# A change to a kernel

A Trainium2 kernel in Tile. Each change is traced through the code before it is run; then its result is given, and at the end why.

## The inputs

From the reference program:

~~~python
D_MODEL = 2048
BATCH = 1
SEQ = 256
DEPTH = 1
CONV_WIDTH = D_MODEL
CONV_K = 3
HEAD_DIM = 128
DILATED_PATTERNS = ((128, 1), (512, 4), (2048, 16))
N_GROUPS = 3
HEADS_PER_GROUP = 8
N_HEADS = N_GROUPS * HEADS_PER_GROUP
ATTN_WIDTH = N_HEADS * HEAD_DIM
ATTN_OUT_WIDTH = HEADS_PER_GROUP * HEAD_DIM
ROT_DIM = HEAD_DIM // 4
ROPE_THETA = 500000.0
BLOCK = 128
D_FF = 5632
FFN_CONV_K = 3
EPS = 1e-6
IN_COLS = 3 * CONV_WIDTH + 3 * ATTN_WIDTH + 2 * D_MODEL
kernel_name = "hybrid_shortconv_dilated_attn_convffn"
_drawn_inputs = setup_inputs
def setup_inputs(seed: int = 0) -> dict:
    key = jax.random.key(seed)
    ks = jax.random.split(key, 16)
    f32 = jnp.float32
    def normal(k, shape, fan_in):
        return jax.random.normal(k, shape, f32) * (fan_in ** -0.5)
    def gain(k, shape):
        return 1.0 + 0.01 * jax.random.normal(k, shape, f32)
    x = jax.random.normal(ks[0], (BATCH, SEQ, D_MODEL), f32)
    offset = jax.random.randint(ks[1], (BATCH, 1), 0, 1024, dtype=jnp.int32)
    positions = offset + jnp.arange(SEQ, dtype=jnp.int32)[None, :]
    return {
        "x": x,
        "positions": positions,
        "mix_norm": gain(ks[2], (DEPTH, D_MODEL)),
        "w_in": normal(ks[3], (DEPTH, D_MODEL, IN_COLS), D_MODEL),
        "conv_mix_w": normal(ks[4], (DEPTH, CONV_K, CONV_WIDTH), CONV_K),
        "w_conv_out": normal(ks[5], (DEPTH, CONV_WIDTH, D_MODEL), CONV_WIDTH),
        "q_norm": gain(ks[6], (DEPTH, HEAD_DIM)),
        "k_norm": gain(ks[7], (DEPTH, HEAD_DIM)),
        "w_attn_out": normal(ks[8], (DEPTH, ATTN_OUT_WIDTH, D_MODEL), ATTN_OUT_WIDTH),
        "w_merge_out": normal(ks[9], (DEPTH, D_MODEL, D_MODEL), D_MODEL),
        "ffn_norm": gain(ks[10], (DEPTH, D_MODEL)),
        "w_up": normal(ks[11], (DEPTH, D_MODEL, 2 * D_FF), D_MODEL),
        "ffn_conv_w": normal(ks[12], (DEPTH, FFN_CONV_K, 2 * D_FF), FFN_CONV_K),
        "w_down": normal(ks[13], (DEPTH, D_FF, D_MODEL), D_FF),
    }
def setup_inputs(seed=0):
    import zlib
    import numpy as np
    out = dict(_drawn_inputs(seed))
    spreads = {}
    factors = {'mix_norm': 5.826, 'q_norm': 8.0, 'k_norm': 8.0, 'ffn_norm': 8.0}
    for name, (base, spread) in spreads.items():
        noise = np.random.default_rng([zlib.crc32(name.encode()), seed]).standard_normal(out[name].shape)
        drawn = base * np.exp(spread * noise) if base else spread * noise
        out[name] = __import__('jax').numpy.asarray(drawn.astype(out[name].dtype))
    for name, factor in factors.items():
        out[name] = (out[name] * factor).astype(out[name].dtype)
    return out
~~~

## The kernel

This version passes the check below.

~~~python
import math
from contextlib import ExitStack
import numpy as np
import concourse.bass as bass
import concourse.tile as tile
from concourse import mybir
from concourse.masks import make_identity
from concourse._compat import with_exitstack
F32 = mybir.dt.float32
F32R = mybir.dt.float32r
I32 = mybir.dt.int32
AF = mybir.ActivationFunctionType
ALU = mybir.AluOpType
AX = mybir.AxisListType
P = 128
D = 2048
S = 256
NT = S // P
KT = D // P
HD = 128
SLOTS = 8
GROUPS = 3
DILATIONS = (1, 4, 16)
SPAN = 128
ATTN_W = GROUPS * SLOTS * HD
FF = 5632
CW = 512
FW = 256
NF = FW // P
ROT = 32
HALF_ROT = 16
THETA = 500000.0
EPS = 1e-6
SCALE = HD ** -0.5
NEG = -3.0e38
COL_CB, COL_CC, COL_CX = 0, D, 2 * D
COL_Q = 3 * D
COL_K = COL_Q + ATTN_W
COL_V = COL_K + ATTN_W
COL_GC = COL_V + ATTN_W
COL_GA = COL_GC + D
K4_BUFS = 24
K2_BUFS = 18
RAW_BUFS = 6
WARM = 12
SPLIT_BUFS = 3
LOAD_AHEAD = 6
SPLIT_AHEAD = 2
def _round_bits(v, bits):
    m, e = math.frexp(v)
    return math.ldexp(round(m * 2 ** bits), e - bits)
@with_exitstack
def hybrid_block(ctx: ExitStack, tc: tile.TileContext, x, positions, mix_norm, w_in, conv_mix_w,
                 w_conv_out, q_norm, k_norm, w_attn_out, w_merge_out, ffn_norm, w_up, ffn_conv_w,
                 w_down, out):
    nc = tc.nc
    PS = bass.MemoryType.PSUM
    cpool = ctx.enter_context(tc.tile_pool(name="consts", bufs=1))
    wpool = ctx.enter_context(tc.tile_pool(name="weights", bufs=1))
    kpool = ctx.enter_context(tc.tile_pool(name="work", bufs=K4_BUFS))
    spool = ctx.enter_context(tc.tile_pool(name="small", bufs=2))
    ps_mm = ctx.enter_context(tc.tile_pool(name="ps_mm", bufs=2, space=PS))
    ps_sc = ctx.enter_context(tc.tile_pool(name="ps_sc", bufs=1, space=PS))
    ps_one = ctx.enter_context(tc.tile_pool(name="ps_one", bufs=2, space=PS))
    def k4(name, dtype=F32):
        return kpool.tile([P, 4 * S], dtype, tag="k4", name=name)
    def k2(name, dtype=F32):
        return kpool.tile([P, 2 * S], dtype, tag="k2", name=name, bufs=K2_BUFS)
    def bank(name):
        return ps_one.tile([P, 512], F32, tag="one", name=name)
    chunks = []
    raws, splits = {}, {}
    issued = {"load": 0, "split": 0}
    def load_to(n):
        while issued["load"] < min(n, len(chunks)):
            i = issued["load"]
            w, r0, kc, c0, cw = chunks[i]
            raws[i] = wpool.tile([P, kc, cw], F32, tag="raw", name="raw", bufs=RAW_BUFS)
            nc.sync.dma_start(raws[i], w[r0:r0 + kc * P, c0:c0 + cw].rearrange("(k p) n -> p k n", p=P))
            issued["load"] += 1
    def split_to(n):
        while issued["split"] < min(n, len(chunks)):
            i = issued["split"]
            load_to(i + 1)
            raw = raws.pop(i)
            hi = wpool.tile(list(raw.shape), F32R, tag="whi", name="whi", bufs=SPLIT_BUFS)
            lo = wpool.tile(list(raw.shape), F32R, tag="wlo", name="wlo", bufs=SPLIT_BUFS)
            nc.scalar.activation(hi, raw, AF.Copy)
            nc.vector.tensor_tensor(lo, raw, hi.bitcast(F32), op=ALU.subtract)
            splits[i] = (hi, lo)
            issued["split"] += 1
    side = []
    def after(n, fn):
        side.append((cur["chunk"] + n, len(side), fn))
    cur = {"chunk": 0}
    def pump():
        while True:
            due = sorted(t for t in side if t[0] <= cur["chunk"])
            if not due:
                return
            side.remove(due[0])
            due[0][2]()
    def flush_side():
        while side:
            t = min(side)
            side.remove(t)
            t[2]()
    blocks = []
    def block(w, c0, r0, kts, mode, src, evac, name):
        kc, cw = (4, FW) if mode == "F" else (2, CW)
        blocks.append((kts, kc, mode, src, evac, name))
        for k in range(0, kts, kc):
            chunks.append((w, r0 + k * P, kc, c0, cw))
    def run_blocks():
        i = 0
        for bi, (kts, kc, mode, src, evac, name) in enumerate(blocks):
            ps = ps_mm.tile([P, 2, 512], F32, tag="mm", name="ps_" + name)
            for k in range(0, kts, kc):
                cur["chunk"] = i
                load_to(i + LOAD_AHEAD)
                split_to(i + SPLIT_AHEAD)
                hi, lo = splits.pop(i)
                end = k + kc >= kts
                order = [(j, m) for j in range(kc) for m in range(2)]
                if end and bi == len(blocks) - 1:
                    order.sort(key=lambda jm: jm[1])
                for j, m in order:
                    kt = k + j
                    xs = src(kt)
                    first, last = kt == 0, kt == kts - 1
                    if mode == "F":
                        w_ = slice(m * P, (m + 1) * P)
                        nc.tensor.matmul(ps[:, m, :], hi[:, j, w_], xs, start=first, stop=False)
                        nc.tensor.matmul(ps[:, m, :S], lo[:, j, w_], xs[:, :S], start=False, stop=last)
                    else:
                        sh, sl = xs[:, m * P:(m + 1) * P], xs[:, S + m * P:S + (m + 1) * P]
                        nc.tensor.matmul(ps[:, m, :], sh, hi[:, j, :], start=first, stop=False)
                        nc.tensor.matmul(ps[:, m, :], sh, lo[:, j, :], start=False, stop=False)
                        nc.tensor.matmul(ps[:, m, :], sl, hi[:, j, :], start=False, stop=last)
                i += 1
                if end:
                    evac(ps)
                pump()
    ident = cpool.tile([P, P], F32, name="ident")
    make_identity(nc, ident)
    ones = cpool.tile([P, P], F32, name="ones")
    nc.vector.memset(ones, 1.0)
    warm = ps_sc.tile([P, 4, S], F32, tag="sc", name="warm")
    for i in range(WARM):
        nc.tensor.matmul(warm[:, 0, :P], ones, ones, start=True, stop=True)
    x_v = x.rearrange("b (t p) d -> p (b t) d", p=P)
    def load_x(c, name):
        v = k4(name).rearrange("p (t n) -> p t n", t=NT)
        nc.sync.dma_start(v, x_v[:, :, c * CW:(c + 1) * CW])
        return v
    prow = cpool.tile([P, P], F32, name="prow")
    nc.scalar.dma_start(prow[0:16, :], mix_norm.rearrange("l (c p) -> (l c) p", p=P))
    fcw = cpool.tile([88, 3, P], F32, name="fcw")
    gq = cpool.tile([P, HD], F32, name="gq")
    gk = cpool.tile([P, HD], F32, name="gk")
    pos = cpool.tile([P, NT], I32, name="pos")
    cols = cpool.tile([P, 80], F32, name="cols")
    fconv = cpool.tile([P, 3, 88], F32, name="fconv")
    def first_gains():
        tp = bank("tp")
        nc.tensor.transpose(tp[:, :16], prow[0:16, :], ident[0:16, 0:16])
        nc.vector.tensor_copy(cols[:, 0:16], tp[:, :16])
    prow2 = cpool.tile([64, P], F32, name="prow2")
    def late_params():
        nc.sync.dma_start(prow2[0:16, :], ffn_norm.rearrange("l (c p) -> (l c) p", p=P))
        nc.sync.dma_start(prow2[16:64, :], conv_mix_w.rearrange("l k (c p) -> (l k c) p", p=P))
        nc.sync.dma_start(fcw, ffn_conv_w.rearrange("l k (c p) -> c (l k) p", p=P))
        nc.sync.dma_start(gq, q_norm.to_broadcast([P, HD]))
        nc.sync.dma_start(gk, k_norm.to_broadcast([P, HD]))
        nc.sync.dma_start(pos, positions.rearrange("b (t p) -> p (b t)", p=P))
    def late_cols():
        tq = bank("tp")
        for k in range(3):
            nc.tensor.transpose(tq[:, k * 88:(k + 1) * 88], fcw[:, k, :], ident[0:88, 0:88])
        nc.tensor.transpose(tq[:, 264:328], prow2, ident[0:64, 0:64])
        nc.vector.tensor_copy(fconv.rearrange("p k c -> p (k c)"), tq[:, :264])
        nc.vector.tensor_copy(cols[:, 16:80], tq[:, 264:328])
    def row_squares(xs, ssq, c):
        junk = k2("junk")
        for t in range(NT):
            nc.scalar.activation(junk, xs[:, t, :], AF.Square, accum_out=ssq[:, t, c:c + 1])
    def parts(t_):
        return t_.rearrange("p (k h s) -> p k h s", k=2, h=2)
    def transposed(xs, c, half, gain0, store, name):
        i = 2 * c + half
        store[i] = k4(name, F32R)
        pv = parts(store[i])
        tp_ = bank("tp")
        for k in range(2):
            for t in range(NT):
                kk = 2 * half + k
                nc.tensor.transpose(tp_[:, k * S + t * P:k * S + (t + 1) * P],
                                    xs[:, t, kk * P:(kk + 1) * P], ident)
        for k in range(2):
            g = cols[:, gain0 + 2 * i + k:gain0 + 2 * i + k + 1]
            src = tp_[:, k * S:(k + 1) * S]
            nc.scalar.activation(pv[:, k, 0, :], src, AF.Copy, scale=g)
            nc.vector.scalar_tensor_tensor(pv[:, k, 1, :], src, g, pv.bitcast(F32)[:, k, 0, :],
                                           op0=ALU.mult, op1=ALU.subtract)
    def rms_rows(ssq, name):
        r = cpool.tile([P, NT], F32, name=name)
        rb = cpool.tile([P, S], F32, name=name + "b")
        nc.vector.tensor_reduce(r, ssq, axis=AX.X, op=ALU.add)
        nc.vector.tensor_scalar(r, r, 1.0 / D, EPS, op0=ALU.mult, op1=ALU.add)
        nc.scalar.activation(r, r, AF.Sqrt)
        nc.vector.reciprocal(r, r)
        return r, rb
    def rms_bcast(r, rb):
        dg = spool.tile([P, NT, P], F32, tag="dg", name="dg", bufs=1)
        for t in range(NT):
            nc.vector.tensor_scalar(dg[:, t, :], ident, r[:, t:t + 1], None, op0=ALU.mult)
        tp_ = bank("tp")
        nc.tensor.matmul(tp_[:, :S], ones, dg.rearrange("p t q -> p (t q)"), start=True, stop=True)
        nc.vector.tensor_copy(rb, tp_[:, :S])
    def v2(t_):
        return t_.rearrange("p (f s) -> p f s", f=NF)
    def bc(rb):
        return rb[:, None, :].to_broadcast([P, NF, S])
    def fsum(ps, name):
        a, u = k2(name + "a"), k2(name)
        nc.scalar.activation(v2(a), ps[:, :, S:], AF.Copy)
        nc.vector.tensor_tensor(v2(u), ps[:, :, :S], v2(a), op=ALU.add)
        return u
    def split2(t_, name):
        p4 = k4(name, F32R)
        pv = parts(p4)
        nc.scalar.activation(pv[:, :, 0, :], v2(t_), AF.Copy)
        nc.vector.tensor_tensor(pv[:, :, 1, :], v2(t_), pv.bitcast(F32)[:, :, 0, :], op=ALU.subtract)
        return p4
    def dwconv(u, tap, name):
        y = k2(name)
        uv, yv = v2(u), v2(y)
        for f in range(NF):
            nc.scalar.activation(yv[:, f, :], uv[:, f, :], AF.Copy, scale=tap(2, f))
            nc.vector.scalar_tensor_tensor(yv[:, f, 1:], uv[:, f, :S - 1], tap(1, f), yv[:, f, 1:],
                                           op0=ALU.mult, op1=ALU.add)
            nc.vector.scalar_tensor_tensor(yv[:, f, 2:], uv[:, f, :S - 2], tap(0, f), yv[:, f, 2:],
                                           op0=ALU.mult, op1=ALU.add)
        return y
    def src_of(store, b0=0):
        def src(kt):
            c, k = divmod(kt, 2)
            return store[b0 + c][:, k * 512:(k + 1) * 512]
        return src
    X = [None] * 8
    x_src = src_of(X)
    cy, m1 = [None] * 8, [None] * 8
    keep = {}
    def ev_cc(nb):
        def evac(ps):
            u = fsum(ps, "cc")
            nc.vector.tensor_tensor(v2(u), v2(u), bc(rb1), op=ALU.mult)
            keep["cc"] = u
        return evac
    def ev_cx(nb):
        def evac(ps):
            u = fsum(ps, "cx")
            nc.vector.tensor_tensor(v2(u), v2(u), bc(rb1), op=ALU.mult)
            nc.vector.tensor_tensor(u, u, keep.pop("cc"), op=ALU.mult)
            c = 32 + 2 * nb
            keep["y"] = dwconv(u, lambda k, f: cols[:, c + k * 16 + f:c + k * 16 + f + 1], "cy")
        return evac
    def ev_cb(nb):
        def evac(ps):
            z = fsum(ps, "cb")
            nc.vector.tensor_tensor(v2(z), v2(z), bc(rb1), op=ALU.mult)
            nc.vector.tensor_tensor(z, z, keep.pop("y"), op=ALU.mult)
            cy[nb] = split2(z, "conv")
        return evac
    def ev_gate(store, nb):
        def evac(ps):
            g = fsum(ps, "gate")
            nc.vector.tensor_tensor(v2(g), v2(g), bc(rb1), op=ALU.mult)
            nc.scalar.activation(g, g, AF.Sigmoid)
            store[nb] = g
        return evac
    gconv, gattn = [None] * 8, [None] * 8
    def ev_conv_out(nb):
        def evac(ps):
            m1[nb] = fsum(ps, "m1")
            nc.vector.tensor_tensor(m1[nb], m1[nb], gconv[nb], op=ALU.mult)
        return evac
    rot = {}
    def rope_tables():
        n = NT * HALF_ROT
        inv = [float(np.float32(THETA ** (-i * (2.0 / ROT)))) for i in range(HALF_ROT)]
        def t(name):
            return spool.tile([P, n], F32, tag=name, name=name, bufs=1)
        posf = cpool.tile([P, NT], F32, name="posf")
        nc.vector.tensor_copy(posf, pos)
        freq = cpool.tile([P, HALF_ROT], F32, name="freq")
        for i in range(HALF_ROT):
            nc.vector.memset(freq[:, i:i + 1], inv[i])
        ang = t("ang")
        for q in range(NT):
            nc.vector.tensor_scalar(ang[:, q * HALF_ROT:(q + 1) * HALF_ROT], freq, posf[:, q:q + 1],
                                    None, op0=ALU.mult)
        MAGIC = 1.5 * 2.0 ** 23
        TWO_PI = 2.0 * math.pi
        def nearest(dst, src, unit):
            nc.vector.tensor_scalar(dst, src, MAGIC * unit, None, op0=ALU.add)
            nc.vector.tensor_scalar(dst, dst, -MAGIC * unit, None, op0=ALU.add)
        def axpy(dst, a, c, b):
            nc.vector.scalar_tensor_tensor(dst, a, c, b, op0=ALU.mult, op1=ALU.add)
        tmp, turns, part = t("tmp"), t("turns"), t("part")
        nc.vector.memset(turns, 0.0)
        for unit in (2.0 ** 20, 2.0 ** 9):
            nearest(part, ang, unit)
            axpy(ang, part, -1.0, ang)
            nc.vector.tensor_scalar(part, part, 1.0 / unit, None, op0=ALU.mult)
            frac = math.fmod(unit / TWO_PI, 1.0)
            frac -= round(frac)
            big = round(frac * 2.0 ** 12) / 2.0 ** 12
            t2 = t("t2")
            nc.vector.tensor_scalar(t2, part, big, None, op0=ALU.mult)
            nearest(tmp, t2, 1.0)
            axpy(t2, tmp, -1.0, t2)
            axpy(t2, part, frac - big, t2)
            nc.vector.tensor_tensor(turns, turns, t2, op=ALU.add)
        c1 = _round_bits(TWO_PI, 12)
        c2 = _round_bits(TWO_PI - c1, 12)
        c3 = TWO_PI - c1 - c2
        def wrap(a):
            nc.vector.tensor_scalar(tmp, a, 1.0 / TWO_PI, None, op0=ALU.mult)
            nearest(tmp, tmp, 1.0)
            for c in (c1, c2, c3):
                axpy(a, tmp, -c, a)
        wrap(ang)
        axpy(ang, turns, TWO_PI, ang)
        wrap(ang)
        nc.vector.tensor_scalar(ang, ang, 3.1415925, -3.1415925, op0=ALU.min, op1=ALU.max)
        sin, hs = t("sin"), t("hs")
        nc.scalar.activation(sin, ang, AF.Sin)
        nc.scalar.activation(hs, ang, AF.Sin, scale=0.5)
        cosd = cpool.tile([P, NT, 2, HALF_ROT], F32, name="cosd")
        sind = cpool.tile([P, NT, 2, HALF_ROT], F32, name="sind")
        nc.vector.tensor_tensor(hs, hs, hs, op=ALU.mult)
        sv, hv = (a.rearrange("p (t i) -> p t i", t=NT) for a in (sin, hs))
        for h in range(2):
            nc.vector.tensor_scalar(cosd[:, :, h, :], hv, -2.0, 1.0, op0=ALU.mult, op1=ALU.add)
            nc.vector.tensor_scalar(sind[:, :, h, :], sv, (-1.0, 1.0)[h], None, op0=ALU.mult)
        rot["cos"], rot["sin"] = cosd, sind
    masks = []
    def make_masks():
        for t in range(NT):
            n = (t + 1) * P
            m = cpool.tile([P, GROUPS, n], F32, name=f"mask{t}")
            d = spool.tile([P, n], I32, tag="maskd", name="maskd", bufs=1)
            nc.gpsimd.iota(d, pattern=[[-1, n]], base=t * P, channel_multiplier=1)
            for g, dil in enumerate(DILATIONS):
                if dil == 1:
                    nc.gpsimd.memset(m[:, g, :], 0.0)
                    nc.gpsimd.affine_select(m[:, g, :], m[:, g, :], pattern=[[1, n]], base=SPAN - t * P,
                                            channel_multiplier=-1, compare_op=ALU.is_ge, fill=NEG)
                else:
                    e = spool.tile([P, n], I32, tag="maske", name="maske", bufs=1)
                    nc.vector.tensor_scalar(e, d, dil - 1, None, op0=ALU.bitwise_and)
                    nc.vector.tensor_scalar(m[:, g, :], e, 0.0, NEG, op0=ALU.not_equal, op1=ALU.mult)
                nc.gpsimd.affine_select(m[:, g, :], m[:, g, :], pattern=[[-1, n]], base=t * P,
                                        channel_multiplier=1, compare_op=ALU.is_ge, fill=NEG)
            masks.append(m)
    qT, kT, vS = {}, {}, {}
    att = [None] * 4
    def ev_qk(store, gain, g, name):
        def evac(ps):
            qs = k4(name + "s")
            q3 = qs.rearrange("p (t n) -> p t n", t=NT)
            for t in range(NT):
                nc.scalar.activation(q3[:, t, :], ps[:, t, :], AF.Copy, scale=r1[:, t:t + 1])
            sq = k4(name + "q")
            nc.scalar.activation(sq, qs, AF.Square)
            rs = spool.tile([P, NT * 4], F32, tag="rs", name="rs")
            nc.vector.tensor_reduce(rs, sq.rearrange("p (h d) -> p h d", d=HD), axis=AX.X, op=ALU.add)
            nc.vector.tensor_scalar(rs, rs, 1.0 / HD, EPS, op0=ALU.mult, op1=ALU.add)
            nc.scalar.activation(rs, rs, AF.Sqrt)
            nc.vector.reciprocal(rs, rs)
            qh = qs.rearrange("p (h d) -> p h d", d=HD)
            nc.vector.tensor_tensor(qh, qh, rs[:, :, None].to_broadcast([P, NT * 4, HD]), op=ALU.mult)
            nc.vector.tensor_tensor(qh, qh, gain[:, None, :].to_broadcast([P, NT * 4, HD]), op=ALU.mult)
            q4 = qs.rearrange("p (t h d) -> p t h d", t=NT, d=HD)
            sv = sq[:, :NT * 4 * ROT].rearrange("p (t h d) -> p t h d", t=NT, d=ROT)
            av = sq[:, 512:512 + NT * 4 * ROT].rearrange("p (t h d) -> p t h d", t=NT, d=ROT)
            cb = rot["cos"].rearrange("p t a i -> p t (a i)")[:, :, None, :].to_broadcast([P, NT, 4, ROT])
            for a, b in ((0, 1), (1, 0)):
                sb = rot["sin"][:, :, a, :][:, :, None, :].to_broadcast([P, NT, 4, HALF_ROT])
                nc.vector.tensor_tensor(sv[:, :, :, a * HALF_ROT:(a + 1) * HALF_ROT],
                                        q4[:, :, :, b * HALF_ROT:(b + 1) * HALF_ROT], sb, op=ALU.mult)
            nc.vector.tensor_tensor(av, q4[:, :, :, :ROT], cb, op=ALU.mult)
            nc.vector.tensor_tensor(q4[:, :, :, :ROT], av, sv, op=ALU.add)
            def turn(h2):
                if h2 == 0:
                    store[g] = k4(name + "T").rearrange("p (h s) -> p h s", h=4)
                tp_ = bank("tp")
                for h in range(2):
                    for t in range(NT):
                        nc.tensor.transpose(tp_[:, h * S + t * P:h * S + (t + 1) * P],
                                            q4[:, t, 2 * h2 + h, :], ident)
                nc.scalar.copy(store[g][:, 2 * h2:2 * h2 + 2, :].rearrange("p h s -> p (h s)"), tp_)
            for h2 in range(2):
                after(2 + h2, lambda h2=h2: turn(h2))
        return evac
    def ev_v(g):
        def evac(ps):
            vS[g] = k4("v").rearrange("p (t n) -> p t n", t=NT)
            for t in range(NT):
                nc.scalar.activation(vS[g][:, t, :], ps[:, t, :], AF.Copy, scale=r1[:, t:t + 1])
        return evac
    def attend(half, s, t, ctxt):
        n = (t + 1) * P
        def scores():
            if s % 2 == 0 and t == 0:
                att[half * 2 + s // 2] = k4("att", F32R)
            sc = ps_sc.tile([P, 4, S], F32, tag="sc", name="sc")
            for g in range(GROUPS):
                nc.tensor.matmul(sc[:, g, :n], qT[g][:, s, t * P:(t + 1) * P], kT[g][:, s, :n],
                                 start=True, stop=True)
            sm = spool.tile([P, GROUPS, n], F32, tag=f"sm{t}", name="sm", bufs=1)
            mx = spool.tile([P, 4], F32, tag="mx", name="mx")
            nc.vector.tensor_tensor(sm, sc[:, :GROUPS, :n], masks[t], op=ALU.add)
            nc.vector.tensor_reduce(mx[:, 0:1], sm, axis=AX.XY, op=ALU.max)
            nc.vector.tensor_scalar(mx[:, 1:2], mx[:, 0:1], -SCALE, None, op0=ALU.mult)
            nc.scalar.activation(sm, sm, AF.Exp, bias=mx[:, 1:2], scale=SCALE, accum_out=mx[:, 2:3])
            nc.vector.reciprocal(mx[:, 3:4], mx[:, 2:3])
            nc.vector.tensor_scalar(sm, sm, mx[:, 3:4], None, op0=ALU.mult)
            ctxt["sm"] = sm
        def values():
            sm = ctxt["sm"]
            nb = GROUPS * (t + 1)
            pT = spool.tile([P, nb, P], F32, tag=f"pT{t}", name="pT", bufs=1)
            blocks_ = [(g, kb) for g in range(GROUPS) for kb in range(t + 1)]
            for b0 in range(0, nb, 3):
                tp_ = bank("tp")
                for i, (g, kb) in enumerate(blocks_[b0:b0 + 3]):
                    nc.tensor.transpose(tp_[:, i * P:(i + 1) * P], sm[:, g, kb * P:(kb + 1) * P], ident)
                eng = nc.vector.tensor_copy if b0 else nc.scalar.copy
                eng(pT[:, b0:b0 + 3, :].rearrange("p b q -> p (b q)"), tp_[:, :3 * P])
            pv = bank("pv")
            for i, (g, kb) in enumerate(blocks_):
                nc.tensor.matmul(pv[:, :P], vS[g][:, kb, s * HD:(s + 1) * HD], pT[:, i, :],
                                 start=i == 0, stop=i == nb - 1)
            av = parts(att[half * 2 + s // 2])
            o = slice(t * P, (t + 1) * P)
            nc.scalar.activation(av[:, s % 2, 0, o], pv[:, :P], AF.Copy)
            nc.vector.tensor_tensor(av[:, s % 2, 1, o], pv[:, :P], av.bitcast(F32)[:, s % 2, 0, o],
                                    op=ALU.subtract)
        return scores, values
    def ev_attention(half, evac0):
        def evac(ps):
            evac0(ps)
            n = 1
            for s in range(4):
                for t in range(NT):
                    sc, va = attend(half, s, t, {})
                    after(n, sc)
                    after(n + 3, va)
                    n += 1
        return evac
    mg = [None] * 8
    def ev_attn_out(nb):
        def evac(ps):
            z = fsum(ps, "mz")
            nc.vector.tensor_tensor(z, z, gattn[nb], op=ALU.mult)
            nc.vector.tensor_tensor(z, z, m1[nb], op=ALU.add)
            mg[nb] = split2(z, "mg")
        return evac
    x2, H2 = [None] * 4, [None] * 8
    ssq2 = cpool.tile([P, NT, 4], F32, name="ssq2")
    norm2 = {}
    def ev_merge(nb):
        def evac(ps):
            x2[nb] = load_x(nb, "x2")
            nc.vector.tensor_tensor(x2[nb], ps, x2[nb], op=ALU.add)
            for half in range(2):
                after(half, lambda half=half: transposed(x2[nb], nb, half, 16, H2, "h2"))
            row_squares(x2[nb], ssq2, nb)
            if nb == 3:
                norm2["r"], norm2["rb"] = rms_rows(ssq2, "r2")
                after(3, lambda: rms_bcast(norm2["r"], norm2["rb"]))
        return evac
    act = {}
    def ev_up(b, is_val):
        def evac(ps):
            u = fsum(ps, "up")
            nc.vector.tensor_tensor(v2(u), v2(u), bc(norm2["rb"]), op=ALU.mult)
            c = b * 2 + (44 if is_val else 0)
            y = dwconv(u, lambda k, f: fconv[:, k, c + f:c + f + 1], "upc")
            if is_val:
                nc.vector.tensor_tensor(y, y, keep.pop("silu"), op=ALU.mult)
                act[b] = split2(y, "act")
            else:
                nc.scalar.activation(y, y, AF.Silu)
                keep["silu"] = y
        return evac
    out_v = out.rearrange("b (t p) d -> p (b t) d", p=P)
    def ev_down(nb, last):
        def evac(ps):
            if not last:
                nc.vector.tensor_tensor(x2[nb], ps, x2[nb], op=ALU.add)
                return
            for t in range(NT):
                nc.vector.tensor_tensor(x2[nb][:, t], ps[:, t], x2[nb][:, t], op=ALU.add)
                nc.sync.dma_start(out_v[:, t, nb * CW:(nb + 1) * CW], x2[nb][:, t])
        return evac
    W_in, W_co, W_ao, W_mo, W_up, W_dn = (w[0] for w in (w_in, w_conv_out, w_attn_out, w_merge_out, w_up, w_down))
    for nb in range(8):
        block(W_in, COL_CC + nb * FW, 0, KT, "F", x_src, ev_cc(nb), "cc")
        block(W_in, COL_CX + nb * FW, 0, KT, "F", x_src, ev_cx(nb), "cx")
        block(W_in, COL_CB + nb * FW, 0, KT, "F", x_src, ev_cb(nb), "cb")
    cy_src = src_of(cy)
    for nb in range(8):
        block(W_in, COL_GC + nb * FW, 0, KT, "F", x_src, ev_gate(gconv, nb), "gc")
        block(W_co, nb * FW, 0, KT, "F", cy_src, ev_conv_out(nb), "co")
    for half in range(2):
        for g in range(GROUPS):
            c = (g * SLOTS + half * 4) * HD
            block(W_in, COL_Q + c, 0, KT, "T", x_src, ev_qk(qT, gq, g, "q"), "q")
            block(W_in, COL_K + c, 0, KT, "T", x_src, ev_qk(kT, gk, g, "k"), "k")
        for g in range(GROUPS):
            c = (g * SLOTS + half * 4) * HD
            ev = ev_v(g)
            if g == GROUPS - 1:
                ev = ev_attention(half, ev)
            block(W_in, COL_V + c, 0, KT, "T", x_src, ev, "v")
        for nb in range(4 * half, 4 * half + 4):
            block(W_in, COL_GA + nb * FW, 0, KT, "F", x_src, ev_gate(gattn, nb), "ga")
    at_src = src_of(att)
    for nb in range(8):
        block(W_ao, nb * FW, 0, SLOTS, "F", at_src, ev_attn_out(nb), "ao")
    m_src = src_of(mg)
    for nb in range(4):
        block(W_mo, nb * CW, 0, KT, "T", m_src, ev_merge(nb), "mo")
    h_src = src_of(H2)
    NB = FF // FW
    for b0, b1 in ((0, NB // 2), (NB // 2, NB)):
        for b in range(b0, b1):
            block(W_up, b * FW, 0, KT, "F", h_src, ev_up(b, False), "ug")
            block(W_up, FF + b * FW, 0, KT, "F", h_src, ev_up(b, True), "uv")
        a_src = src_of(act, b0)
        for nb in range(4):
            block(W_dn, nb * CW, b0 * FW, 2 * (b1 - b0), "T", a_src, ev_down(nb, b1 == NB), "dn")
    ssq1 = cpool.tile([P, NT, 4], F32, name="ssq1")
    xt = []
    for c in range(4):
        xt.append(load_x(c, "x"))
        load_to(c + 1)
    late_params()
    first_gains()
    r1 = rb1 = None
    def start_x(c):
        for half in range(2):
            transposed(xt[c], c, half, 0, X, "xT")
    def rms_first():
        nonlocal r1, rb1
        r1, rb1 = rms_rows(ssq1, "r1")
    start_x(0)
    for c in range(1, 4):
        after(c - 1, lambda c=c: start_x(c))
    for c in range(4):
        after(2, lambda c=c: row_squares(xt[c], ssq1, c))
    rms_at = [rms_first, lambda: rms_bcast(r1, rb1), late_cols, rope_tables, make_masks]
    for n, fn in zip((2, 2, 4, 30, 40), rms_at):
        after(n, fn)
    run_blocks()
    flush_side()
_INS = ["x", "positions", "mix_norm", "w_in", "conv_mix_w", "w_conv_out", "q_norm", "k_norm",
        "w_attn_out", "w_merge_out", "ffn_norm", "w_up", "ffn_conv_w", "w_down"]
def kernel(**inputs):
    import concourse.bacc as _bacc
    from concourse.bass_utils import run_bass_kernel_spmd as _run
    nc = _bacc.Bacc("TRN2", target_bir_lowering=False, num_devices=1)
    arrays, args = {}, []
    for name in _INS:
        a = np.ascontiguousarray(inputs[name])
        arrays[f"in_{name}"] = a
        args.append(nc.dram_tensor(f"in_{name}", a.shape, mybir.dt.from_np(a.dtype), kind="ExternalInput").ap())
    o = nc.dram_tensor("out_0", (1, S, D), F32, kind="ExternalOutput").ap()
    with tile.TileContext(nc) as tc:
        hybrid_block(tc, *args, o)
    r = _run(nc, [arrays], core_ids=[0])
    return r.results[0]["out_0"]
~~~

## The check

Each version is built for the chip and then run in the instruction-level simulator with its race detector on. The run must end, and the outputs must be finite and agree with the reference within bounds. A version can fail by a data race, a semaphore race, a deadlock, NaN or inf, wrong values, a read of memory that it has not written, or a refusal by the build. The simulator fills memory that was never written with NaN and refuses most reads of bytes that still belong to an earlier tile. Tile gives a tile its slot at its first write; tiles of one tag take their slots in the order in which the code first writes them, while other ready work may be reordered; a deadlock over slots is found when the kernel is built.

## Change 1, to the kernel above

~~~diff
--- before.py
+++ after.py
@@ -42,7 +42,7 @@
 K4_BUFS = 24
 K2_BUFS = 18
 RAW_BUFS = 6
-WARM = 12
+WARM = 7
 SPLIT_BUFS = 3
 LOAD_AHEAD = 6
 SPLIT_AHEAD = 2
@@ -85,14 +85,16 @@
             raw = raws.pop(i)
             hi = wpool.tile(list(raw.shape), F32R, tag="whi", name="whi", bufs=SPLIT_BUFS)
             lo = wpool.tile(list(raw.shape), F32R, tag="wlo", name="wlo", bufs=SPLIT_BUFS)
-            nc.scalar.activation(hi, raw, AF.Copy)
-            nc.vector.tensor_tensor(lo, raw, hi.bitcast(F32), op=ALU.subtract)
+            last["act"] = nc.scalar.activation(hi, raw, AF.Copy)
+            last["dve"] = nc.vector.tensor_tensor(lo, raw, hi.bitcast(F32), op=ALU.subtract)
             splits[i] = (hi, lo)
             issued["split"] += 1
+    last = {}
     side = []
     def after(n, fn):
-        side.append((cur["chunk"] + n, len(side), fn))
-    cur = {"chunk": 0}
+        cur["n"] += 1
+        side.append((cur["chunk"] + n, cur["n"], fn))
+    cur = {"chunk": 0, "n": 0}
     def pump():
         while True:
             due = sorted(t for t in side if t[0] <= cur["chunk"])
@@ -100,47 +102,60 @@
                 return
             side.remove(due[0])
             due[0][2]()
+    def behind(fn):
+        def run():
+            with tc.issue_after(last["act"].ins), tc.issue_after(last["dve"].ins):
+                fn()
+        return run
     def flush_side():
         while side:
             t = min(side)
             side.remove(t)
             t[2]()
-    blocks = []
-    def block(w, c0, r0, kts, mode, src, evac, name):
-        kc, cw = (4, FW) if mode == "F" else (2, CW)
-        blocks.append((kts, kc, mode, src, evac, name))
+    blocks, steps = [], []
+    def block(w, c0, r0, kts, mode, src, evac, name, kc=None):
+        full, cw = (4, FW) if mode == "F" else (2, CW)
+        kc = kc or full
+        b = {"kts": kts, "mode": mode, "src": src, "evac": evac, "name": name}
+        blocks.append(b)
         for k in range(0, kts, kc):
+            steps.append((b, k, kc))
             chunks.append((w, r0 + k * P, kc, c0, cw))
+    def interleave(n):
+        half = n // 2
+        for seq in (steps, chunks):
+            head = seq[:n]
+            seq[:n] = [head[i // 2 + (i % 2) * half] for i in range(n)]
     def run_blocks():
-        i = 0
-        for bi, (kts, kc, mode, src, evac, name) in enumerate(blocks):
-            ps = ps_mm.tile([P, 2, 512], F32, tag="mm", name="ps_" + name)
-            for k in range(0, kts, kc):
-                cur["chunk"] = i
-                load_to(i + LOAD_AHEAD)
-                split_to(i + SPLIT_AHEAD)
-                hi, lo = splits.pop(i)
-                end = k + kc >= kts
-                order = [(j, m) for j in range(kc) for m in range(2)]
-                if end and bi == len(blocks) - 1:
-                    order.sort(key=lambda jm: jm[1])
-                for j, m in order:
-                    kt = k + j
-                    xs = src(kt)
-                    first, last = kt == 0, kt == kts - 1
-                    if mode == "F":
-                        w_ = slice(m * P, (m + 1) * P)
-                        nc.tensor.matmul(ps[:, m, :], hi[:, j, w_], xs, start=first, stop=False)
-                        nc.tensor.matmul(ps[:, m, :S], lo[:, j, w_], xs[:, :S], start=False, stop=last)
-                    else:
-                        sh, sl = xs[:, m * P:(m + 1) * P], xs[:, S + m * P:S + (m + 1) * P]
-                        nc.tensor.matmul(ps[:, m, :], sh, hi[:, j, :], start=first, stop=False)
-                        nc.tensor.matmul(ps[:, m, :], sh, lo[:, j, :], start=False, stop=False)
-                        nc.tensor.matmul(ps[:, m, :], sl, hi[:, j, :], start=False, stop=last)
-                i += 1
-                if end:
-                    evac(ps)
-                pump()
+        for i, (b, k, kc) in enumerate(steps):
+            kts, src = b["kts"], b["src"]
+            if k == 0:
+                b["ps"] = ps_mm.tile([P, 2, 512], F32, tag="mm", name="ps_" + b["name"])
+            ps = b["ps"]
+            cur["chunk"] = i
+            pump()
+            load_to(i + LOAD_AHEAD)
+            split_to(i + SPLIT_AHEAD)
+            hi, lo = splits.pop(i)
+            end = k + kc >= kts
+            order = [(j, m) for j in range(kc) for m in range(2)]
+            if end and b is blocks[-1]:
+                order.sort(key=lambda jm: jm[1])
+            for j, m in order:
+                kt = k + j
+                xs = src(kt)
+                first, last = kt == 0, kt == kts - 1
+                if b["mode"] == "F":
+                    w_ = slice(m * P, (m + 1) * P)
+                    nc.tensor.matmul(ps[:, m, :], hi[:, j, w_], xs, start=first, stop=False)
+                    nc.tensor.matmul(ps[:, m, :S], lo[:, j, w_], xs[:, :S], start=False, stop=last)
+                else:
+                    sh, sl = xs[:, m * P:(m + 1) * P], xs[:, S + m * P:S + (m + 1) * P]
+                    nc.tensor.matmul(ps[:, m, :], sh, hi[:, j, :], start=first, stop=False)
+                    nc.tensor.matmul(ps[:, m, :], sh, lo[:, j, :], start=False, stop=False)
+                    nc.tensor.matmul(ps[:, m, :], sl, hi[:, j, :], start=False, stop=last)
+            if end:
+                b["evac"](ps)
     ident = cpool.tile([P, P], F32, name="ident")
     make_identity(nc, ident)
     ones = cpool.tile([P, P], F32, name="ones")
@@ -149,9 +164,9 @@
     for i in range(WARM):
         nc.tensor.matmul(warm[:, 0, :P], ones, ones, start=True, stop=True)
     x_v = x.rearrange("b (t p) d -> p (b t) d", p=P)
-    def load_x(c, name):
-        v = k4(name).rearrange("p (t n) -> p t n", t=NT)
-        nc.sync.dma_start(v, x_v[:, :, c * CW:(c + 1) * CW])
+    def load_x(t_, c, cw):
+        v = t_.rearrange("p (t n) -> p t n", t=NT)
+        nc.sync.dma_start(v, x_v[:, :, c * cw:(c + 1) * cw])
         return v
     prow = cpool.tile([P, P], F32, name="prow")
     nc.scalar.dma_start(prow[0:16, :], mix_norm.rearrange("l (c p) -> (l c) p", p=P))
@@ -167,12 +182,12 @@
         nc.vector.tensor_copy(cols[:, 0:16], tp[:, :16])
     prow2 = cpool.tile([64, P], F32, name="prow2")
     def late_params():
-        nc.sync.dma_start(prow2[0:16, :], ffn_norm.rearrange("l (c p) -> (l c) p", p=P))
-        nc.sync.dma_start(prow2[16:64, :], conv_mix_w.rearrange("l k (c p) -> (l k c) p", p=P))
-        nc.sync.dma_start(fcw, ffn_conv_w.rearrange("l k (c p) -> c (l k) p", p=P))
-        nc.sync.dma_start(gq, q_norm.to_broadcast([P, HD]))
-        nc.sync.dma_start(gk, k_norm.to_broadcast([P, HD]))
-        nc.sync.dma_start(pos, positions.rearrange("b (t p) -> p (b t)", p=P))
+        nc.gpsimd.dma_start(prow2[0:16, :], ffn_norm.rearrange("l (c p) -> (l c) p", p=P))
+        nc.gpsimd.dma_start(prow2[16:64, :], conv_mix_w.rearrange("l k (c p) -> (l k c) p", p=P))
+        nc.gpsimd.dma_start(fcw, ffn_conv_w.rearrange("l k (c p) -> c (l k) p", p=P))
+        nc.gpsimd.dma_start(gq, q_norm.to_broadcast([P, HD]))
+        nc.gpsimd.dma_start(gk, k_norm.to_broadcast([P, HD]))
+        nc.gpsimd.dma_start(pos, positions.rearrange("b (t p) -> p (b t)", p=P))
     def late_cols():
         tq = bank("tp")
         for k in range(3):
@@ -182,20 +197,19 @@
         nc.vector.tensor_copy(cols[:, 16:80], tq[:, 264:328])
     def row_squares(xs, ssq, c):
         junk = k2("junk")
+        n = xs.shape[2]
         for t in range(NT):
-            nc.scalar.activation(junk, xs[:, t, :], AF.Square, accum_out=ssq[:, t, c:c + 1])
+            nc.scalar.activation(junk[:, :n], xs[:, t, :], AF.Square, accum_out=ssq[:, t, c:c + 1])
     def parts(t_):
         return t_.rearrange("p (k h s) -> p k h s", k=2, h=2)
-    def transposed(xs, c, half, gain0, store, name):
-        i = 2 * c + half
+    def transposed(xs, i, gain0, store, name):
         store[i] = k4(name, F32R)
         pv = parts(store[i])
         tp_ = bank("tp")
         for k in range(2):
             for t in range(NT):
-                kk = 2 * half + k
                 nc.tensor.transpose(tp_[:, k * S + t * P:k * S + (t + 1) * P],
-                                    xs[:, t, kk * P:(kk + 1) * P], ident)
+                                    xs[:, t, k * P:(k + 1) * P], ident)
         for k in range(2):
             g = cols[:, gain0 + 2 * i + k:gain0 + 2 * i + k + 1]
             src = tp_[:, k * S:(k + 1) * S]
@@ -368,41 +382,39 @@
     att = [None] * 4
     def ev_qk(store, gain, g, name):
         def evac(ps):
-            qs = k4(name + "s")
-            q3 = qs.rearrange("p (t n) -> p t n", t=NT)
+            qs = k4(name + "s").rearrange("p (t n) -> p t n", t=NT)
             for t in range(NT):
-                nc.scalar.activation(q3[:, t, :], ps[:, t, :], AF.Copy, scale=r1[:, t:t + 1])
-            sq = k4(name + "q")
-            nc.scalar.activation(sq, qs, AF.Square)
-            rs = spool.tile([P, NT * 4], F32, tag="rs", name="rs")
-            nc.vector.tensor_reduce(rs, sq.rearrange("p (h d) -> p h d", d=HD), axis=AX.X, op=ALU.add)
-            nc.vector.tensor_scalar(rs, rs, 1.0 / HD, EPS, op0=ALU.mult, op1=ALU.add)
-            nc.scalar.activation(rs, rs, AF.Sqrt)
-            nc.vector.reciprocal(rs, rs)
-            qh = qs.rearrange("p (h d) -> p h d", d=HD)
-            nc.vector.tensor_tensor(qh, qh, rs[:, :, None].to_broadcast([P, NT * 4, HD]), op=ALU.mult)
-            nc.vector.tensor_tensor(qh, qh, gain[:, None, :].to_broadcast([P, NT * 4, HD]), op=ALU.mult)
-            q4 = qs.rearrange("p (t h d) -> p t h d", t=NT, d=HD)
-            sv = sq[:, :NT * 4 * ROT].rearrange("p (t h d) -> p t h d", t=NT, d=ROT)
-            av = sq[:, 512:512 + NT * 4 * ROT].rearrange("p (t h d) -> p t h d", t=NT, d=ROT)
-            cb = rot["cos"].rearrange("p t a i -> p t (a i)")[:, :, None, :].to_broadcast([P, NT, 4, ROT])
-            for a, b in ((0, 1), (1, 0)):
-                sb = rot["sin"][:, :, a, :][:, :, None, :].to_broadcast([P, NT, 4, HALF_ROT])
-                nc.vector.tensor_tensor(sv[:, :, :, a * HALF_ROT:(a + 1) * HALF_ROT],
-                                        q4[:, :, :, b * HALF_ROT:(b + 1) * HALF_ROT], sb, op=ALU.mult)
-            nc.vector.tensor_tensor(av, q4[:, :, :, :ROT], cb, op=ALU.mult)
-            nc.vector.tensor_tensor(q4[:, :, :, :ROT], av, sv, op=ALU.add)
-            def turn(h2):
-                if h2 == 0:
-                    store[g] = k4(name + "T").rearrange("p (h s) -> p h s", h=4)
+                nc.scalar.activation(qs[:, t, :], ps[:, t, :], AF.Copy, scale=r1[:, t:t + 1])
+            store[g] = k4(name + "T").rearrange("p (h s) -> p h s", h=4)
+            def normed(t):
+                q = qs[:, t, :]
+                sq = k2(name + "q")
+                nc.scalar.activation(sq, q, AF.Square)
+                rs = spool.tile([P, 4], F32, tag="rs", name="rs")
+                nc.vector.tensor_reduce(rs, sq.rearrange("p (h d) -> p h d", d=HD), axis=AX.X, op=ALU.add)
+                nc.vector.tensor_scalar(rs, rs, 1.0 / HD, EPS, op0=ALU.mult, op1=ALU.add)
+                nc.scalar.activation(rs, rs, AF.Sqrt)
+                nc.vector.reciprocal(rs, rs)
+                qh = q.rearrange("p (h d) -> p h d", d=HD)
+                nc.vector.tensor_tensor(qh, qh, rs[:, :, None].to_broadcast([P, 4, HD]), op=ALU.mult)
+                nc.vector.tensor_tensor(qh, qh, gain[:, None, :].to_broadcast([P, 4, HD]), op=ALU.mult)
+                sv = sq[:, :4 * ROT].rearrange("p (h d) -> p h d", d=ROT)
+                av = sq[:, 256:256 + 4 * ROT].rearrange("p (h d) -> p h d", d=ROT)
+                cb = rot["cos"][:, t].rearrange("p a i -> p (a i)")[:, None, :].to_broadcast([P, 4, ROT])
+                for a, b in ((0, 1), (1, 0)):
+                    sb = rot["sin"][:, t, a, :][:, None, :].to_broadcast([P, 4, HALF_ROT])
+                    nc.vector.tensor_tensor(sv[:, :, a * HALF_ROT:(a + 1) * HALF_ROT],
+                                            qh[:, :, b * HALF_ROT:(b + 1) * HALF_ROT], sb, op=ALU.mult)
+                nc.vector.tensor_tensor(av, qh[:, :, :ROT], cb, op=ALU.mult)
+                nc.vector.tensor_tensor(qh[:, :, :ROT], av, sv, op=ALU.add)
+            def turned(t):
                 tp_ = bank("tp")
-                for h in range(2):
-                    for t in range(NT):
-                        nc.tensor.transpose(tp_[:, h * S + t * P:h * S + (t + 1) * P],
-                                            q4[:, t, 2 * h2 + h, :], ident)
-                nc.scalar.copy(store[g][:, 2 * h2:2 * h2 + 2, :].rearrange("p h s -> p (h s)"), tp_)
-            for h2 in range(2):
-                after(2 + h2, lambda h2=h2: turn(h2))
+                for h in range(4):
+                    nc.tensor.transpose(tp_[:, h * P:(h + 1) * P], qs[:, t, h * HD:(h + 1) * HD], ident)
+                nc.scalar.copy(store[g][:, :, t * P:(t + 1) * P], tp_.rearrange("p (h s) -> p h s", h=4))
+            for t in range(NT):
+                after(1 + t, lambda t=t: normed(t))
+                after(4 + t, lambda t=t: turned(t))
         return evac
     def ev_v(g):
         def evac(ps):
@@ -412,6 +424,8 @@
         return evac
     def attend(half, s, t, ctxt):
         n = (t + 1) * P
+        blocks_ = [(g, kb) for g in range(GROUPS) for kb in range(t + 1)]
+        nb = len(blocks_)
         def scores():
             if s % 2 == 0 and t == 0:
                 att[half * 2 + s // 2] = k4("att", F32R)
@@ -428,18 +442,18 @@
             nc.vector.reciprocal(mx[:, 3:4], mx[:, 2:3])
             nc.vector.tensor_scalar(sm, sm, mx[:, 3:4], None, op0=ALU.mult)
             ctxt["sm"] = sm
-        def values():
+        def turned():
             sm = ctxt["sm"]
-            nb = GROUPS * (t + 1)
             pT = spool.tile([P, nb, P], F32, tag=f"pT{t}", name="pT", bufs=1)
-            blocks_ = [(g, kb) for g in range(GROUPS) for kb in range(t + 1)]
             for b0 in range(0, nb, 3):
                 tp_ = bank("tp")
                 for i, (g, kb) in enumerate(blocks_[b0:b0 + 3]):
                     nc.tensor.transpose(tp_[:, i * P:(i + 1) * P], sm[:, g, kb * P:(kb + 1) * P], ident)
                 eng = nc.vector.tensor_copy if b0 else nc.scalar.copy
                 eng(pT[:, b0:b0 + 3, :].rearrange("p b q -> p (b q)"), tp_[:, :3 * P])
-            pv = bank("pv")
+            ctxt["pT"] = pT
+        def values():
+            pT, pv = ctxt["pT"], bank("pv")
             for i, (g, kb) in enumerate(blocks_):
                 nc.tensor.matmul(pv[:, :P], vS[g][:, kb, s * HD:(s + 1) * HD], pT[:, i, :],
                                  start=i == 0, stop=i == nb - 1)
@@ -448,16 +462,15 @@
             nc.scalar.activation(av[:, s % 2, 0, o], pv[:, :P], AF.Copy)
             nc.vector.tensor_tensor(av[:, s % 2, 1, o], pv[:, :P], av.bitcast(F32)[:, s % 2, 0, o],
                                     op=ALU.subtract)
-        return scores, values
+        return scores, turned, values
     def ev_attention(half, evac0):
         def evac(ps):
             evac0(ps)
-            n = 1
+            n = 3
             for s in range(4):
                 for t in range(NT):
-                    sc, va = attend(half, s, t, {})
-                    after(n, sc)
-                    after(n + 3, va)
+                    for d, fn in zip((0, 3, 5), attend(half, s, t, {})):
+                        after(n + d, fn)
                     n += 1
         return evac
     mg = [None] * 8
@@ -473,10 +486,11 @@
     norm2 = {}
     def ev_merge(nb):
         def evac(ps):
-            x2[nb] = load_x(nb, "x2")
+            x2[nb] = load_x(k4("x2"), nb, CW)
             nc.vector.tensor_tensor(x2[nb], ps, x2[nb], op=ALU.add)
             for half in range(2):
-                after(half, lambda half=half: transposed(x2[nb], nb, half, 16, H2, "h2"))
+                after(half, lambda half=half: transposed(x2[nb][:, :, half * 2 * P:(half + 1) * 2 * P],
+                                                         2 * nb + half, 16, H2, "h2"))
             row_squares(x2[nb], ssq2, nb)
             if nb == 3:
                 norm2["r"], norm2["rb"] = rms_rows(ssq2, "r2")
@@ -508,8 +522,8 @@
         return evac
     W_in, W_co, W_ao, W_mo, W_up, W_dn = (w[0] for w in (w_in, w_conv_out, w_attn_out, w_merge_out, w_up, w_down))
     for nb in range(8):
-        block(W_in, COL_CC + nb * FW, 0, KT, "F", x_src, ev_cc(nb), "cc")
-        block(W_in, COL_CX + nb * FW, 0, KT, "F", x_src, ev_cx(nb), "cx")
+        block(W_in, COL_CC + nb * FW, 0, KT, "F", x_src, ev_cc(nb), "cc", 4 if nb else 2)
+        block(W_in, COL_CX + nb * FW, 0, KT, "F", x_src, ev_cx(nb), "cx", 4 if nb else 2)
         block(W_in, COL_CB + nb * FW, 0, KT, "F", x_src, ev_cb(nb), "cb")
     cy_src = src_of(cy)
     for nb in range(8):
@@ -543,28 +557,28 @@
         a_src = src_of(act, b0)
         for nb in range(4):
             block(W_dn, nb * CW, b0 * FW, 2 * (b1 - b0), "T", a_src, ev_down(nb, b1 == NB), "dn")
-    ssq1 = cpool.tile([P, NT, 4], F32, name="ssq1")
+    interleave(2 * KT // 2)
+    ssq1 = cpool.tile([P, NT, 8], F32, name="ssq1")
     xt = []
-    for c in range(4):
-        xt.append(load_x(c, "x"))
-        load_to(c + 1)
-    late_params()
-    first_gains()
+    for i in range(8):
+        xt.append(load_x(k2("x"), i, FW))
+        if i < 3:
+            load_to(2 * i + 2)
     r1 = rb1 = None
-    def start_x(c):
-        for half in range(2):
-            transposed(xt[c], c, half, 0, X, "xT")
     def rms_first():
         nonlocal r1, rb1
+        for i in range(8):
+            row_squares(xt[i], ssq1, i)
         r1, rb1 = rms_rows(ssq1, "r1")
-    start_x(0)
-    for c in range(1, 4):
-        after(c - 1, lambda c=c: start_x(c))
-    for c in range(4):
-        after(2, lambda c=c: row_squares(xt[c], ssq1, c))
-    rms_at = [rms_first, lambda: rms_bcast(r1, rb1), late_cols, rope_tables, make_masks]
-    for n, fn in zip((2, 2, 4, 30, 40), rms_at):
-        after(n, fn)
+    first_gains()
+    for i in range(8):
+        after(max(0, 2 * i - 1), lambda i=i: transposed(xt[i], i, 0, X, "xT"))
+    after(14, behind(late_params))
+    after(14, behind(rms_first))
+    after(15, lambda: rms_bcast(r1, rb1))
+    after(18, late_cols)
+    after(40, behind(rope_tables))
+    after(50, behind(make_masks))
     run_blocks()
     flush_side()
 _INS = ["x", "positions", "mix_norm", "w_in", "conv_mix_w", "w_conv_out", "q_norm", "k_norm",
~~~

### Trace

1. The diff, hunk by hunk.
 - `WARM` goes from 12 to 7 (warm-up matmuls into the `sc` tag).
 - `split_to` records its instructions in a dict `last`; `after` numbers entries from `cur["n"]`.
 - `behind` wraps a side task in two `tc.issue_after` blocks.
 - `block` takes `kc` and fills a flat `steps` list; `interleave` permutes the heads of `steps` and `chunks`; `run_blocks` walks `steps`, and `pump()` moves from after the evacuation to the start of a step.
 - `load_x` takes a tile; `late_params` moves to the gpsimd queue; `row_squares` and `transposed` use 256-wide pieces.
 - `ev_qk` splits into `normed(t)` and `turned(t)`, with `sq` now under tag `k2`; attention becomes three stages.
 - The first `cc` and `cx` blocks get `kc=2` and are interleaved; x becomes eight `k2` tiles; the delays of the start tasks change (14, 14, 15, 18, 40, 50).

2. Name `last`. `split_to` writes `last["act"]`, a variable of `hybrid_block` bound by `last = {}` before any call. `first, last = kt == 0, kt == kts - 1` sits inside `run_blocks`, so it makes a separate local there. The dict is not overwritten. At step 14 `behind` reads both keys, which earlier splits filled. Closed.

3. Interleave. `KT` is 16, so block cc(0) gives steps k = 0, 2, ..., 14 (8 steps), and cx(0) gives 8 more. `interleave(2 * KT // 2)` is `interleave(16)`, with half = 8. Index 0 is cc k=0, index 1 is cx k=0, index 2 is cc k=2, and so on; index 14 is `head[7]`, cc k=14; index 15 is `head[15]`, cx k=14. `chunks` gets the same permutation, before the first `load_to`, so chunk i still belongs to step i.

4. PSUM with two open accumulations. Each `mm` tile is `[P, 2, 512]` F32, 4 KiB, two banks; two buffers give each of cc(0) and cx(0) its own banks. The Trainium skill's PSUM page says a first matmul clears the written bits only in its own bank and quadrants. Within one bank the first matmul covers all 512 columns and later ones accumulate. The third `mm` tile, cb(0), comes at step 16, after both evacuations have been traced. Banks total 4 + 2 + 2 = 8. Closed.

5. X before its use. Step i reads kt = 2*(i//2) and the next one, which is `X[i//2]`. The task for X[j] is due at `max(0, 2 * i - 1)` with i meaning j: X[0] at 0, X[1] at 1, X[4] at 7, X[7] at 13. Their first users are steps 0, 2, 8 and 14. With `pump()` at the start of a step each is traced earlier. `first_gains` writes `cols[:, 0:16]` before `run_blocks`, and for X `transposed` reads columns 0 to 15 only. Closed.

6. Does the first evacuation find its normalisation? The tasks are queued while `cur["chunk"]` is 0, so the due steps are the bare delays: `after(14, behind(rms_first))`, `after(15, lambda: rms_bcast(r1, rb1))`. At step 14 `pump()` takes entries with `t[0] <= cur["chunk"]`, so `late_params` and `rms_first` run and `rms_bcast` does not. `rms_first` binds `rb1` to a new tile from `rms_rows`, which writes `r` but never `rb`. The step then does its matmuls; `end = k + kc >= kts` is 14 + 2 >= 16, true, so `b["evac"](ps)` runs `ev_cc(0)` at once. That traces `nc.vector.tensor_tensor(v2(u), v2(u), bc(rb1), op=ALU.mult)`.
 The only writer of `rb1` is `nc.vector.tensor_copy(rb, tp_[:, :S])` in `rms_bcast`, traced at the start of step 15. The read therefore precedes the write in program order, so dependency tracking has no earlier write on which to make it wait. The later write can only be ordered after this read. The bytes of `rb1` are read while nothing has written them, on every schedule.
 In the earlier code cc ended at chunk 3 and the broadcast was pumped at chunk 2, so the order was right there.

7. Convolution taps. `after(18, late_cols)` is pumped at step 18; it alone writes `cols[:, 16:80]` (and `fconv`). cx(0) ends at step 15 and `ev_cx(0)` calls `dwconv` with `c = 32 + 2 * nb`, tap column `c + k * 16 + f`: columns 32 to 33, 48 to 49 and 64 to 65. Nothing has written those at step 15. In this case the tile does hold a slot, because `first_gains` wrote columns 0 to 15, so this is a plain read of unwritten columns as a ScalarE scale and as VectorE scalars. In the earlier code `late_cols` was due at chunk 4 and cx ended at chunk 7. This is a second read before write, independent of step 6.

8. Slots of `k2` at the start. Eight x tiles, eight `junk` tiles, then `cca` and `cc` make 18, equal to `K2_BUFS`. Further tiles wait on x or `junk` tiles, whose users (`transposed` up to step 13, `row_squares` at step 14) are all traced by then. No cycle.

9. `late_params` on gpsimd: plain copies without a cast or transpose, into SBUF; legal. Their readers are `late_cols`, `rope_tables` and `ev_qk`, all traced after step 14. Closed.

10. `ev_qk`. `normed` is due at +1 and +2, `turned` at +4 and +5, a T block takes 8 steps. `sq` is 512 wide; `sv` takes columns 0 to 127 and `av` 256 to 383, disjoint. `turned` fills four 128-column blocks of one bank and writes `store[g][:, :, t * P:(t + 1) * P]`. The last k block is followed by 24 v steps before scores. Closed.

11. Attention. The last `values` is due at 10 + 5 = 15 steps after the last v step; four `ga` blocks take 16 steps, so `att` is complete before the first `ao` step. For half 0 the next rebinding of `qT[0]` comes at 16 + 8 = 24 steps. Closed.

12. Merge. A task with `after(0)` from the last merge step i is pumped at i+1, before the first `up` matmul; H2[7] is written then and read at i+4. `rms_bcast` for `r2` is pumped at i+3, and the first `up` evacuation is at i+4. So the second normalisation is in order, unlike the first.

13. Weighing. Steps 6 and 7 both show bytes read before any traced write of them; both are certain, as the order is fixed in Python. Step 6 is met first: `bc(rb1)` in `ev_cc(0)` at step 14, before `rms_bcast` at step 15. Were it reported as a non-finite value the label would be E, but the simulator's notion of an unwritten read fits it more directly. A build refusal over a tile read without a slot is a lesser possibility. The forecast is a read of memory that was never written.

Verdict before the run: it reads memory that it has not written, or goes out of bounds (chance of passing: 2 in 100).

### Result

The version read memory that it had not written, or went out of bounds.

~~~text
RuntimeError: Attempt to read data for sbuf tensor r1b_444 (id: 92) accessed memory that's uninitialized
~~~

## Trying a fix

Step 6 found this fault: `r1b` in the message is the tile that `rms_rows` names for `rb1`, read in `ev_cc(0)` at step 14 before `rms_bcast` at 15. Step 7 found its twin, `cols` read at step 15 before `late_cols` at 18. Both delays must shrink to 14 and 15.

~~~diff
--- before.py
+++ after.py
@@ -576,6 +576,6 @@
     after(14, behind(late_params))
     after(14, behind(rms_first))
-    after(15, lambda: rms_bcast(r1, rb1))
-    after(18, late_cols)
+    after(14, lambda: rms_bcast(r1, rb1))
+    after(15, late_cols)
     after(40, behind(rope_tables))
     after(50, behind(make_masks))
~~~

Entries due together run by number, so step 14 traces `late_params`, `rms_first`, `rms_bcast`, then its matmuls and `ev_cc(0)`. Step 15 traces `late_cols` before `ev_cx(0)`. TensorE now meets the broadcast and the transposes earlier, but they wait only on work traced before them, and each bank is copied out at once, so no cycle over `one` is expected. A fault in attention or the merge could still have been hidden; the slot counts there agree. Chance of passing: 87 in 100.

The patched version passed the check.

The run confirms that both readers now find written bytes, though not on a chip. Neither new delay was tested alone. The patch cures the fault; it gives up the step between `rms_first` and `rms_bcast`, now pumped together, and leaves one step instead of four between `late_params` and `late_cols`. "Both delays must shrink to 14 and 15" is too strong: `after(14, late_cols)` also comes before `ev_cx(0)`, and `rms_first` and `rms_bcast` could both be due at 13, after `X[7]`.

## Why change 1 failed

The deciding rule is that Tile orders accesses as they are traced, so a write traced later cannot feed an earlier read. The same rule holds for the taps of `cols`. In the passing kernel the tasks were pumped at chunks 2 and 4, after that chunk's evacuation, while cc ended at chunk 3 and cx at chunk 7. A chip would be harmed too (not run): the code multiplies by whatever bytes lie there.

The trace in hindsight. The forecast was right. Step 6 decided it, by comparing the pump at step 14 with the evacuation in the same step. Step 1 is wrong in one detail: `row_squares` takes the width of its argument, and `ev_merge` still passes it the 512-wide `x2[nb]`. The result settles the doubt in step 13: the checker reported an uninitialized read, not a NaN and not a build refusal. Step 7's second fault was not reached by the failing run. The patched version mends it in the same patch, so no run showed it by itself. There `late_params`, due at 14, is still traced before `late_cols`, due at 15.

To carry over. When a change reorders or splits chunks and moves deferred tasks, list for each early reader, evacuation or task, the point at which it is traced, and check that every part of a tile that it reads has a writer traced before that point; within one step this depends on whether the pump comes before or after the evacuation.
